# A change to a kernel

A Trainium2 kernel in Tile. Each change is traced through the code before it is run; then its result is given, and at the end why.

## The inputs

From the reference program:

~~~python
D_MODEL = 1024
BATCH = 1
SEQ = 256
DEPTH = 2
HEAD_DIM = 64
NSA_HEADS = 8
NSA_KV_GROUPS = 2
NSA_HPG = NSA_HEADS // NSA_KV_GROUPS
MOBA_HEADS = 8
CMP_STRIDE = 16
CMP_LEN = 2 * CMP_STRIDE
CMP_HIDDEN = 128
SEL_BLOCK = 64
SEL_TOPK = 16
WINDOW = 512
MOBA_BLOCK = 256
MOBA_TOPK = 3
Q_CHUNK = 128
ROPE_THETA = 10000.0
D_FF = -(-8 * D_MODEL // (3 * 256)) * 256
NEG = -1e30
FORCE_SCORE = 1e4
NSA_QW = NSA_HEADS * HEAD_DIM
NSA_KVW = NSA_KV_GROUPS * HEAD_DIM
NSA_GATEW = NSA_HEADS * 3
MOBA_W = MOBA_HEADS * HEAD_DIM
BRANCH_GATEW = 2 * D_MODEL
IN_SPLITS = (NSA_QW, NSA_KVW, NSA_KVW, NSA_KVW, NSA_KVW, NSA_KVW, NSA_KVW, NSA_GATEW, MOBA_W, MOBA_W, MOBA_W, BRANCH_GATEW)
IN_COLS = NSA_QW + 6 * NSA_KVW + NSA_GATEW + 3 * MOBA_W + BRANCH_GATEW
kernel_name = "nsa_moba_gated_hybrid_trunk"
_drawn_inputs = setup_inputs
def setup_inputs(seed: int = 0) -> dict:
    key = jax.random.key(seed)
    ks = jax.random.split(key, 24)
    def nrm(k, shape, s):
        return jax.random.normal(k, shape, jnp.float32) * s
    L, D, DH = DEPTH, D_MODEL, HEAD_DIM
    positions = (jnp.arange(SEQ, dtype=jnp.int32)[None, :] +
                 jax.random.randint(ks[2], (BATCH, 1), 0, 1024, dtype=jnp.int32)).astype(jnp.int32)
    return {
        "x": nrm(ks[0], (BATCH, SEQ, D), 1.0),
        "c": nrm(ks[1], (BATCH, D), 1.0),
        "positions": positions,
        "w_ada": nrm(ks[3], (L, D, 6 * D), 0.5 * D ** -0.5),
        "b_ada": nrm(ks[4], (L, 6 * D), 0.02),
        "norm_mix": 1.0 + nrm(ks[5], (L, D), 0.02),
        "norm_ffn": 1.0 + nrm(ks[6], (L, D), 0.02),
        "w_in": nrm(ks[7], (L, D, IN_COLS), D ** -0.5),
        "nsa_q_gain": 1.0 + nrm(ks[8], (L, DH), 0.02),
        "nsa_k_gain": 1.0 + nrm(ks[9], (L, DH), 0.02),
        "nsa_cmp_pe": nrm(ks[10], (L, CMP_LEN, DH), 0.1),
        "nsa_cmp_k_w1": nrm(ks[11], (L, CMP_LEN * DH, CMP_HIDDEN), (CMP_LEN * DH) ** -0.5),
        "nsa_cmp_k_w2": nrm(ks[12], (L, CMP_HIDDEN, DH), CMP_HIDDEN ** -0.5),
        "nsa_cmp_v_w1": nrm(ks[13], (L, CMP_LEN * DH, CMP_HIDDEN), (CMP_LEN * DH) ** -0.5),
        "nsa_cmp_v_w2": nrm(ks[14], (L, CMP_HIDDEN, DH), CMP_HIDDEN ** -0.5),
        "moba_q_gain": 1.0 + nrm(ks[15], (L, DH), 0.02),
        "moba_k_gain": 1.0 + nrm(ks[16], (L, DH), 0.02),
        "w_up_nsa": nrm(ks[17], (L, NSA_QW, D), NSA_QW ** -0.5),
        "w_up_moba": nrm(ks[18], (L, MOBA_W, D), MOBA_W ** -0.5),
        "w_out": nrm(ks[19], (L, D, D), D ** -0.5),
        "w_ffn_in": nrm(ks[20], (L, D, 2 * D_FF), D ** -0.5),
        "w_ffn_out": nrm(ks[21], (L, D_FF, D), D_FF ** -0.5),
    }
def setup_inputs(seed=0):
    import zlib
    import numpy as np
    out = dict(_drawn_inputs(seed))
    spreads = {}
    factors = {'norm_mix': 8.0,
     'norm_ffn': 6.443,
     'nsa_q_gain': 8.0,
     'nsa_k_gain': 8.0,
     'nsa_cmp_pe': 8.0,
     'moba_q_gain': 8.0,
     'moba_k_gain': 8.0}
    for name, (base, spread) in spreads.items():
        noise = np.random.default_rng([zlib.crc32(name.encode()), seed]).standard_normal(out[name].shape)
        drawn = base * np.exp(spread * noise) if base else spread * noise
        out[name] = __import__('jax').numpy.asarray(drawn.astype(out[name].dtype))
    for name, factor in factors.items():
        out[name] = (out[name] * factor).astype(out[name].dtype)
    return out
~~~

## The kernel

This version passes the check below. Parts that the changes do not touch are left out, as marked.

~~~python
from contextlib import ExitStack
import concourse.bass as bass
import concourse.tile as tile
from concourse import mybir
from concourse.masks import make_identity
from concourse._compat import with_exitstack
F32 = mybir.dt.float32
F32R = mybir.dt.float32r
BF16 = mybir.dt.bfloat16
I32 = mybir.dt.int32
AF = mybir.ActivationFunctionType
ALU = mybir.AluOpType
AX = mybir.AxisListType
PSUM = bass.MemoryType.PSUM
P = 128
NEG = -1e30
EPS = 1e-6
INV_FREQ = [
    1.0, 0.7498942017555237, 0.5623413324356079, 0.4216965138912201, 0.3162277638912201,
    0.23713736236095428, 0.17782793939113617, 0.1333521455526352, 0.10000000149011612,
    0.07498941570520401, 0.05623412877321243, 0.04216964915394783, 0.03162277862429619,
    0.0237137358635664, 0.017782794311642647, 0.01333521492779255, 0.009999999776482582,
# ... lines 23 to 27 left out
TWO_PI = 6.283185307179586
# ... lines 29 to 32 left out
PHASE = ["start"]
def mark(s):
    PHASE[0] = s
@with_exitstack
def trunk_kernel(ctx, tc, A):
    nc = tc.nc
    L = A["w_in"].shape[0]
    D = A["x"].shape[-1]
    S = A["x"].shape[-2]
    DH = 64
    NT = S // P
    KD = D // P
    DFF = A["w_ffn_out"].shape[1]
    KF = DFF // P
# ... lines 47 to 49 left out
    cp = ctx.enter_context(tc.tile_pool(name="cp", bufs=1))
    xp = ctx.enter_context(tc.tile_pool(name="xp", bufs=1))
    wp = ctx.enter_context(tc.tile_pool(name="wp", bufs=1))
    pc = ctx.enter_context(tc.tile_pool(name="pc", bufs=1))
    tp = ctx.enter_context(tc.tile_pool(name="tp", bufs=1))
    sm = ctx.enter_context(tc.tile_pool(name="sm", bufs=4))
    ps = ctx.enter_context(tc.tile_pool(name="ps", bufs=1, space=PSUM))
    NB = {"acc": 3, "s": 2, "t": 2, "y": 1}
    def bank(tag):
        return ps.tile([P, 512], F32, tag=tag, name="b_" + tag, bufs=NB[tag])
    def piece(dt=F32):
        return pc.tile([P, 512], dt, tag="pc", name="pc", bufs=20)
    def hpiece():
        return pc.tile([P, 512], F32R, tag="hp", name="hp", bufs=8)
    def temp(dt=F32):
        return tp.tile([P, 512], dt, tag="tmp", name="tmp", bufs=6)
    def atemp(dt=F32):
        return tp.tile([P, 512], dt, tag="atmp", name="atmp", bufs=5)
    def small(n, tag, bufs=4):
        return sm.tile([P, n], F32, tag=tag, name=tag, bufs=bufs)
    def v3(t, b):
        return t.rearrange("p (a b) -> p a b", b=b)
    mm = nc.tensor.matmul
    ident = cp.tile([P, P], F32, name="ident")
    make_identity(nc, ident)
    identb = cp.tile([P, P], BF16, name="identb")
    nc.vector.tensor_copy(identb, ident)
    ones = cp.tile([P, P], F32, name="ones")
    nc.vector.memset(ones, 1.0)
    mhalf = cp.tile([P, 1], F32, name="mhalf")
    nc.vector.memset(mhalf, -0.5)
    c_rows = temp()[:KD, :P]
    nc.sync.dma_start(c_rows, A["c"].rearrange("b (k p) -> (b k) p", p=P))
    x = [xp.tile([P, D], F32, name=f"x{t}") for t in range(NT)]
    zb = [cp.tile([P, 512], F32, name=f"zb{i}") for i in range(1)]
    for z in zb:
        nc.gpsimd.memset(z, 0.0)
    th = temp()[:KD, :P]
    nc.scalar.activation(th, c_rows, AF.Tanh, scale=0.5)
    cs = temp()[:KD, :P]
    nc.vector.scalar_tensor_tensor(cs, th, 1.0, c_rows, op0=ALU.add, op1=ALU.mult)
    pb = bank("t")
    nc.tensor.transpose(pb[:, :KD], cs, ident[:KD, :KD])
    cT = cp.tile([P, KD], F32, name="cT")
    nc.vector.tensor_scalar(cT, pb[:, :KD], 0.5, None, op0=ALU.mult)
    norm_rows = temp()[:2 * L * KD, :P]
    pe_rows = temp()[:L * 16, :P]
    normT = cp.tile([P, 2, L, KD], F32, name="normT")
    peT = cp.tile([P, L, 16], F32, name="peT")
    sincos = cp.tile([P, 2, 3, 32], F32, name="sincos")
    nsin = cp.tile([P, 3, 2, 32], F32, name="nsin")
    maskd = cp.tile([P, P], BF16, name="maskd")
    maskc = cp.tile([P, NT, 256], BF16, name="maskc")
    rowv = cp.tile([P, 1], F32, name="rowv")
    def consts_a():
        nc.scalar.dma_start(norm_rows[:L * KD], A["norm_mix"].rearrange("l (k p) -> (l k) p", p=P))
        nc.scalar.dma_start(norm_rows[L * KD:], A["norm_ffn"].rearrange("l (k p) -> (l k) p", p=P))
        b = bank("t")
        nc.tensor.transpose(b[:, :2 * L * KD], norm_rows, ident[:2 * L * KD, :2 * L * KD])
        nc.vector.tensor_copy(normT.rearrange("p a l k -> p (a l k)"), b[:, :2 * L * KD])
    def consts_b():
        nc.scalar.dma_start(pe_rows, A["nsa_cmp_pe"].rearrange("l (j r) d -> (l j) (r d)", r=2))
        posi = cp.tile([P, 3], I32, name="posi")
        nc.gpsimd.memset(posi, 0)
        for t in range(NT):
            nc.scalar.dma_start(posi[:, t:t + 1], pos[t * P:(t + 1) * P].unsqueeze(1))
        pcmp = pos[31:S].unsqueeze(1)
        ncmp = S // 16 - 1
        pcmp = bass.AP(tensor=pos.tensor, offset=pos.offset + 31, ap=[[16, ncmp], [1, 1]])
        for g in range(2):
            nc.scalar.dma_start(posi[g * 32:g * 32 + ncmp, 2:3], pcmp)
        inv = temp()[:, :32]
        iv = A["inv_freq"]
        nc.scalar.dma_start(inv, bass.AP(tensor=iv.tensor, offset=iv.offset, ap=[[0, P], [1, 32]]))
        b = bank("t")
        nc.tensor.transpose(b[:, :L * 16], pe_rows, ident[:L * 16, :L * 16])
        nc.vector.tensor_copy(peT.rearrange("p l j -> p (l j)"), b[:, :L * 16])
        posf = small(3, "posf", 1)
        nc.vector.tensor_copy(posf, posi)
        ang = temp()[:, :96].rearrange("p (a b) -> p a b", b=32)
        kk = temp()[:, :96].rearrange("p (a b) -> p a b", b=32)
        nc.vector.tensor_tensor(ang, posf[:, :, None].to_broadcast([P, 3, 32]),
                                inv[:, None, :].to_broadcast([P, 3, 32]), op=ALU.mult)
        a2 = ang.rearrange("p a b -> p (a b)")
        k2 = kk.rearrange("p a b -> p (a b)")
        MAGIC = 12582912.0
        nc.vector.tensor_scalar(k2, a2, 1.0 / TWO_PI, None, op0=ALU.mult)
        nc.vector.tensor_scalar(k2, k2, MAGIC, None, op0=ALU.add)
        nc.vector.tensor_scalar(k2, k2, -MAGIC, None, op0=ALU.add)
        for c in (C1, C2, C3, C4):
            nc.vector.scalar_tensor_tensor(a2, k2, -c, a2, op0=ALU.mult, op1=ALU.add)
        PIF = 3.1415925
        nc.vector.tensor_scalar(a2, a2, PIF, -PIF, op0=ALU.min, op1=ALU.max)
        nc.scalar.activation(sincos[:, 1].rearrange("p a b -> p (a b)"), a2, AF.Sin)
        nc.vector.tensor_scalar(k2, a2, -1.0, None, op0=ALU.mult)
        nc.vector.tensor_tensor(a2, a2, k2, op=ALU.max)
        nc.vector.tensor_scalar(a2, a2, -1.0, TWO_PI / 4, op0=ALU.mult, op1=ALU.add)
        nc.scalar.activation(sincos[:, 0].rearrange("p a b -> p (a b)"), a2, AF.Sin)
        nc.vector.tensor_scalar(nsin[:, :, 0, :], sincos[:, 1], -1.0, None, op0=ALU.mult)
        nc.vector.tensor_copy(nsin[:, :, 1, :], sincos[:, 1])
        ji = temp(I32)
        nc.gpsimd.iota(ji[:, :P], pattern=[[1, P]], base=0, channel_multiplier=-1)
        nc.vector.tensor_scalar(maskd, ji[:, :P], 0.0, NEG, op0=ALU.is_gt, op1=ALU.mult)
        jc = temp(I32)
        nc.gpsimd.iota(jc.rearrange("p (t h n) -> p t h n", t=NT, h=8),
                       pattern=[[-P, NT], [0, 8], [16, 32]], base=31, channel_multiplier=-1)
        nc.vector.tensor_scalar(maskc.rearrange("p t n -> p (t n)"), jc, 0.0, NEG,
                                op0=ALU.is_gt, op1=ALU.mult)
        pi = small(1, "pi", 1)
        nc.vector.tensor_scalar(pi, ji[:, 0:1], -31.0, None, op0=ALU.is_le)
        nc.vector.tensor_copy(rowv, pi)
    CT, ST = {}, {}
    def rope_tables(l):
        b = bank("t")
        gr = temp()
        for i, nm in enumerate(("nsa_q_gain", "nsa_k_gain", "moba_q_gain", "moba_k_gain")):
# ... lines 166 to 169 left out
        G = gt[:, :256].rearrange("p (a d) -> p a d", d=DH)
        for t in range(3):
            np_, gs_ = (P, slice(0, 4)) if t < 2 else (64, slice(1, 2))
            na = gs_.stop - gs_.start
            ct = cp.tile([P, na, DH], F32, name=f"ct{t}", tag=f"ct{t}")
            st = cp.tile([P, na, DH], F32, name=f"st{t}", tag=f"st{t}")
# ... lines 176 to 185 left out
    WB = {"raw": 3, "hi": 4, "lo": 4}
    def load_raw(srcs, tag="raw"):
        raw = wp.tile([P, 2048], F32, tag=tag, name=tag, bufs=WB[tag])
        for dst, src in srcs:
            nc.sync.dma_start(dst(raw), src)
        return raw
    def load_unit(src, kt, n, split_rows=False):
        w = kt * n
        if split_rows:
            def mk(g):
                return lambda r: r[g * 64:(g + 1) * 64, :w].rearrange("p (k n) -> p k n", k=kt)
# ... lines 197 to 201 left out
        hi = wp.tile([P, 2048], F32R, tag="hi", name="hi", bufs=4)
        lo = wp.tile([P, 2048], F32R, tag="lo", name="lo", bufs=4)
        nc.scalar.activation(hi[:, :w], raw[:, :w], AF.Copy)
        nc.vector.tensor_tensor(lo[:, :w], raw[:, :w], hi[:, :w].bitcast(F32), op=ALU.subtract)
        u.hi = hi[:, :w].rearrange("p (k n) -> p k n", k=kt)
        u.lo = lo[:, :w].rearrange("p (k n) -> p k n", k=kt)
        u.kt, u.n = kt, n
        return u
    def mm3(o, xs, wh, wl, first, last):
        xh, xl = xs
        mm(o, xh, wh, start=first, stop=False)
        mm(o, xh, wl, start=False, stop=False)
        mm(o, xl, wh, start=False, stop=last)
    def proj(o, xs, units):
        n = units[0].n
        seq = [(u, k) for u in units for k in range(u.kt)]
        for i, (u, k) in enumerate(seq):
            mm3(o[:, :n], xs[i], u.hi[:, k], u.lo[:, k], i == 0, i == len(seq) - 1)
    def split_piece(src, scale=None, hp=False):
        hi, lo = (hpiece(), hpiece()) if hp else (piece(F32R), piece(F32R))
        if scale is None:
            nc.scalar.activation(hi, src, AF.Copy)
            nc.vector.tensor_tensor(lo, src, hi.bitcast(F32), op=ALU.subtract)
        else:
            nc.scalar.activation(hi, src, AF.Copy, scale=scale)
            nc.vector.scalar_tensor_tensor(lo, src, scale, hi.bitcast(F32), op0=ALU.mult, op1=ALU.subtract)
        return [(hi[:, j * P:(j + 1) * P], lo[:, j * P:(j + 1) * P]) for j in range(4)]
    ada = {}
    def ada_gen(l):
        r = {}
        ada[l] = r
        for nm in ("sh_m", "A_m", "sh_f", "A_f"):
            r[nm] = cp.tile([P, KD], F32, name=f"{nm}{l}", tag=nm, bufs=2)
        order = [(0, 0), (1, 0), (0, 1), (1, 1), (2, 0), (2, 1), (3, 0), (4, 0), (3, 1), (4, 1), (5, 0), (5, 1)]
        for i, (kind, half) in enumerate(order):
            c0 = kind * D + half * 512
            z = zb[0]
            nc.sync.dma_start(z[0:1, :], A["b_ada"][l:l + 1, c0:c0 + 512])
            acc = tp.tile([P, 512], F32, tag="ada", name="ada", bufs=2)
            for u in range(2):
                raw = load_raw([(lambda r_: r_.rearrange("p (k n) -> p k n", k=4),
                                 A["w_ada"][l, u * 512:(u + 1) * 512, c0:c0 + 512]
                                 .rearrange("(k p) n -> p k n", p=P))],
                               "lo" if l == 0 and i < 2 else "raw")
                for k in range(4):
                    kk = u * 4 + k
                    nc.vector.scalar_tensor_tensor(acc, raw[:, k * 512:(k + 1) * 512], cT[:, kk:kk + 1],
                                                   z if kk == 0 else acc, op0=ALU.mult, op1=ALU.add)
                if u == 0:
                    yield
            b = bank("t")
            ks = slice(half * 4, half * 4 + 4)
            if kind in (2, 5):
                nm = "g_m" if kind == 2 else "g_f"
                if half == 0:
                    r[nm] = tp.tile([P, D], F32, tag="gbc", name="gbc", bufs=1)
                mm(b, ones, acc, start=True, stop=True)
                nc.scalar.activation(r[nm][:, half * 512:(half + 1) * 512], b, AF.Copy)
            else:
                for k in range(4):
                    mm(b[:, k:k + 1], acc[:, k * P:(k + 1) * P], ones[:, 0:1], start=True, stop=True)
                if kind in (0, 3):
                    nc.vector.tensor_copy(r["sh_m" if kind == 0 else "sh_f"][:, ks], b[:, :4])
                else:
                    nm, f = ("A_m", 0) if kind == 1 else ("A_f", 1)
                    nc.vector.scalar_tensor_tensor(r[nm][:, ks], b[:, :4], 1.0, normT[:, f, l, ks],
                                                   op0=ALU.add, op1=ALU.mult)
            yield
    ada_it = {}
    def ada_steps(l, n):
        if l >= L:
            return
        if l not in ada_it:
            ada_it[l] = ada_gen(l)
        pm = PHASE[0]
        mark("ada")
        for _ in range(n):
            next(ada_it[l], None)
        mark(pm)
    def rstd_of(ss, n, mul, add, tag):
        r = small(n, tag)
        nc.vector.tensor_scalar(r, ss, mul, add, op0=ALU.mult, op1=ALU.add)
        nc.gpsimd.tensor_tensor(r, r, mhalf.to_broadcast([P, n]), op=ALU.pow)
        return r
    def h_norm(t):
        xr = [temp(), temp()]
        s2 = small(2, "ssx2")
        ss = small(1, "ssx")
        for i in range(2):
            nc.scalar.activation(xr[i], x[t][:, i * 512:(i + 1) * 512], AF.Square, accum_out=s2[:, i:i + 1])
        nc.vector.tensor_tensor(ss, s2[:, 0:1], s2[:, 1:2], op=ALU.add)
        r = rstd_of(ss, 1, 1.0 / D, EPS, "rx")
        for i in range(2):
            nc.vector.tensor_scalar(xr[i], x[t][:, i * 512:(i + 1) * 512], r, None, op0=ALU.mult)
        return xr
    def h_trans(xr):
        b = bank("t")
        for k in range(4):
            nc.tensor.transpose(b[:, k * P:(k + 1) * P], xr[:, k * P:(k + 1) * P], ident)
        return b
    def h_mod(src, half, Am, SHm):
        h = temp()
        for k in range(4):
            kk = half * 4 + k
            nc.vector.tensor_scalar(h[:, k * P:(k + 1) * P], src[:, k * P:(k + 1) * P], Am[:, kk:kk + 1],
                                    SHm[:, kk:kk + 1], op0=ALU.mult, op1=ALU.add)
        return split_piece(h, hp=True)
    def h_chain(t, Am, SHm):
        pm = PHASE[0]
        mark("hchain")
        xr = h_norm(t)
        res = []
        for half in range(2):
            res += h_mod(h_trans(xr[half]), half, Am, SHm)
        mark(pm)
        return res
    hk = cp.tile([P, 64], F32, name="hk")
    hv = cp.tile([P, 128], F32, name="hv")
    kbd_tok = cp.tile([64, 128], F32, name="kbd_tok")
    vbd = [cp.tile([P, 128], F32, name=f"vbd{u}") for u in range(2)]
    kbd = cp.tile([P, 64], F32, name="kbd")
    for z in (hk, hv, kbd_tok, *vbd):
        nc.gpsimd.memset(z, 0.0)
    def rope(dst, src, nh, ci, t, rows=P):
        s3 = src.rearrange("p (h d) -> p h d", d=DH)
        s4 = src.rearrange("p (h two d) -> p h two d", two=2, d=32)
        tmp = temp()
        n = nh * DH
        ctb = CT[t][:rows, ci, None, :].to_broadcast([rows, nh, DH])
        stb = ST[t][:rows, ci, None, :].rearrange("p o (two d) -> p o two d", two=2).to_broadcast([rows, nh, 2, 32])
        tmp2 = temp()
        nc.vector.tensor_tensor(tmp[:rows, :n].rearrange("p (h d) -> p h d", d=DH), s3, ctb, op=ALU.mult)
        nc.vector.tensor_tensor(tmp2[:rows, :n].rearrange("p (h two d) -> p h two d", two=2, d=32),
                                s4[:, :, ::-1, :], stb, op=ALU.mult)
        return tmp[:rows, :n], tmp2[:rows, :n]
    def sumsq(srcs, n, tag):
        sq = temp()
        o = 0
        for s, w in srcs:
            nc.scalar.activation(sq[:, o:o + w], s, AF.Square)
            o += w
        ss = small(n, tag)
        nc.vector.tensor_reduce(ss, v3(sq[:, :o], DH), op=ALU.add, axis=AX.X)
        return ss
    def part(o, xs, u, k0, first, last):
        for k in range(u.kt):
            mm3(o[:, :u.n], xs[k0 + k], u.hi[:, k], u.lo[:, k], first and k == 0, last and k == u.kt - 1)
    def sublayer_mix(l, h):
        W = A["w_in"][l]
        mark(f"{l}grpA")
        def win(c0, n, kh):
            return load_unit(W[kh * 512:(kh + 1) * 512, c0:c0 + n], 4, n)
        kT, vsw, gates, qaT, rqa = {}, {}, {}, {}, {}
        yaT, ybT = {}, {}
        qbT, kbT, vb, rqb = {}, {}, {}, {}
        E = [atemp(), atemp()]
        def heads_T(src):
            bt = bank("t")
            for p in range(4):
                nc.tensor.transpose(bt[:, p * P:(p + 1) * P], src[:, p * P:(p + 1) * P], ident)
            d = piece()
            nc.scalar.activation(d, bt, AF.Copy)
            return d
        def post_grpA(t, b1, b2):
# ... lines 366 to 385 left out
            v = sm.tile([P, 2, 128], F32, tag="vsw", name="vsw", bufs=2)
# ... lines 387 to 389 left out
            g = sm.tile([P, 24], F32, tag="gates", name="gates", bufs=2)
# ... lines 391 to 401 left out
            kt_ = sm.tile([P, 2, 128], F32, tag="kT", name="kT", bufs=2)
            nc.scalar.activation(kt_.rearrange("p a b -> p (a b)"), bt[:, :256], AF.Copy)
            kT[t] = kt_
        def post_qa(t, b):
            ss = sumsq([(b, 512)], 8, "ss8")
            rqa[t] = rstd_of(ss, 8, 1.0, DH * EPS, "rqa")
            a, c = rope(None, b, 8, 0, t)
            q = temp()
            nc.vector.tensor_tensor(q.rearrange("p (c g d) -> p g c d", c=4, g=2),
                                    a.rearrange("p (g c d) -> p g c d", g=2, c=4),
                                    c.rearrange("p (g c d) -> p g c d", g=2, c=4), op=ALU.add)
            qaT[t] = heads_T(q)
        def post_qb(t, b):
            ss = sumsq([(b, 512)], 8, "ss8")
            rqb[t] = rstd_of(ss, 8, 1.0, DH * EPS, "rqb")
            a, c = rope(None, b, 8, 2, t)
            nc.vector.tensor_tensor(a, a, c, op=ALU.add)
            qbT[t] = heads_T(a)
        def post_kb(t, b):
            ss = sumsq([(b, 512)], 8, "ss8")
            r = rstd_of(ss, 8, 1.0 / DH, EPS, "rkb")
            a, c = rope(None, b, 8, 3, t)
            nc.vector.tensor_tensor(a, a, c, op=ALU.add)
            nc.vector.tensor_tensor(v3(a, DH), v3(a, DH), r[:, :, None].to_broadcast([P, 8, DH]), op=ALU.mult)
            kbT[t] = heads_T(a)
        def post_vb(t, b):
            v = piece()
            nc.scalar.activation(v, b, AF.Copy)
            vb[t] = v
        tg = {}
        def mk_gbr(c):
            def post(t, b):
                g = piece()
                nc.scalar.activation(g, b, AF.Tanh, scale=0.5)
                tg[(c, t)] = g
            return post
        def dense(c0, n, post, label, after=None):
            us = [win(c0, n, 0), win(c0, n, 1)]
            for t in range(NT):
                b = bank("acc")
                for i, u in enumerate(us):
                    mark(f"{l}{label}")
                    part(b, h[t], u, 4 * i, i == 0, i == 1)
                    if i == 1:
                        post(t, b)
                    yield
            if after:
                after()
        def mlp():
            mark(f"{l}mlp")
            for kv, nm in ((0, "k"), (1, "v")):
                raw = load_raw([(lambda r_: r_.rearrange("p (j h) -> p j h", h=128),
                                 A[f"nsa_cmp_{nm}_w1"][l].rearrange("(j p) h -> p j h", p=P))])
                w1 = raw.rearrange("p (j h) -> p j h", h=128)
                w2 = sm.tile([P, DH], F32, tag="w2", name="w2", bufs=2)
                nc.sync.dma_start(w2, A[f"nsa_cmp_{nm}_w2"][l])
                b = bank("s")
                o = b[:, :30].rearrange("p (g i) -> p g i", g=2)
                for j in range(16):
                    Ej = E[j // 8].rearrange("p (c i j) -> p c i j", c=4, j=8)
                    i0 = j // 8
                    mm(o, w1[:, j], Ej[:, kv * 2:kv * 2 + 2, i0:i0 + 15, j % 8], start=(j == 0), stop=(j == 15))
                hx = small(30, "hx", 2)
                nc.scalar.activation(hx, b[:, :30], AF.Copy)
                h2 = small(30, "h2", 2)
                nc.scalar.activation(h2, b[:, :30], AF.Square)
                nc.vector.tensor_scalar(h2, h2, 0.044715, 1.0, op0=ALU.mult, op1=ALU.add)
                nc.vector.tensor_tensor(h2, h2, hx, op=ALU.mult)
                nc.scalar.activation(h2, h2, AF.Tanh, scale=0.7978845608028654)
                nc.vector.scalar_tensor_tensor(h2, h2, 1.0, hx, op0=ALU.add, op1=ALU.mult)
                h23 = h2.rearrange("p (g i) -> p g i", g=2)
                if kv == 0:
                    nc.vector.tensor_scalar(hk.rearrange("p (g i) -> p g i", g=2)[:, :, :15], h23, 0.5, None,
                                            op0=ALU.mult)
                    b = bank("s")
                    mm(b[:64, :64], hk, w2, start=True, stop=True)
                    sq = small(64, "sqc", 1)
                    ss = small(1, "ssc", 1)
                    nc.scalar.activation(sq[:64], b[:64, :64], AF.Square, accum_out=ss[:64])
                    r = small(1, "rc", 1)
                    nc.vector.tensor_scalar(r[:64], ss[:64], 1.0 / DH, EPS, op0=ALU.mult, op1=ALU.add)
                    nc.gpsimd.tensor_tensor(r[:64], r[:64], mhalf[:64], op=ALU.pow)
                    a, c = rope(None, b[:64, :64], 1, 0, 2, rows=64)
                    for g in range(2):
                        pr = slice(g * 32, g * 32 + 32)
                        nc.vector.tensor_tensor(a[pr], a[pr], c[pr], op=ALU.add)
                        nc.vector.tensor_scalar(kbd_tok[pr, g * 64:(g + 1) * 64], a[pr], r[pr], None, op0=ALU.mult)
                    bt = bank("t")
                    nc.tensor.transpose(bt[:, :64], kbd_tok, ident[:64, :64])
                    nc.scalar.activation(kbd, bt[:, :64], AF.Copy)
                else:
                    for u in range(2):
                        nc.vector.tensor_scalar(hv.rearrange("p (u g i) -> p u g i", u=2, g=2)[:, u, :, :15], h23,
                                                0.5, None, op0=ALU.mult)
                    b = bank("s")
                    mm(b[:, :64], hv, w2, start=True, stop=True)
                    for u in range(2):
                        for g in range(2):
                            pr = slice(u * 64 + g * 32, u * 64 + g * 32 + 32)
                            nc.scalar.activation(vbd[u][pr, g * 64:(g + 1) * 64], b[pr, :64], AF.Copy)
        def scores(s, t, nh, qs, ks):
            nk = (t + 1) * P
            for i in range(nh):
                so = s[:, i * nk:(i + 1) * nk]
                if t == 0:
                    mm(so, qs(i), ks(i, 0), start=True, stop=False)
                else:
                    mm(so[:, :P], qs(i), ks(i, 0), start=True, stop=True)
                    mm(so[:, P:], qs(i), ks(i, 1), start=True, stop=False)
                mm(so[:, t * P:], identb, maskd, start=False, stop=True)
        def softmax_T(s, t, nh, rbc, cols, gate):
            nk = (t + 1) * P
            s3 = s[:, :nh * nk].rearrange("p (h k) -> p h k", k=nk)
            nm = small(4, "nm")[:, :nh]
            nc.vector.tensor_reduce(nm, s3, op=ALU.max, axis=AX.X, negate=True)
            nb = small(4, "nb")[:, :nh]
            rbc(nb, nm)
            pt = atemp()
            rs = small(4, "rs")[:, :nh]
            p3 = pt.rearrange("p (h k) -> p h k", h=nh)
            for i in range(nh):
                nc.scalar.activation(p3[:, i], s3[:, i], AF.Exp, bias=nb[:, i:i + 1], scale=cols[i],
                                     accum_out=rs[:, i:i + 1])
            ri = small(4, "ri")[:, :nh]
            nc.vector.reciprocal(ri, rs)
            if gate is not None:
                gate(ri)
            if t == 0:
                nc.vector.tensor_tensor(p3, p3, ri[:, :, None].to_broadcast([P, nh, nk]), op=ALU.mult)
            else:
                for i in range(nh):
                    nc.scalar.activation(p3[:, i], p3[:, i], AF.Copy, scale=ri[:, i:i + 1])
            bt = bank("t")
            for c in range(4):
                nc.tensor.transpose(bt[:, c * P:(c + 1) * P], pt[:, c * P:(c + 1) * P], ident)
            d = atemp()
            nc.scalar.activation(d, bt, AF.Copy)
            return d
        def pb(a):
            return a.rearrange("p (c b) -> p c b", b=2)
        def nsa_cmp(t):
            q = v3(qaT[t], P)
            rq = rqa[t]
            rq_pg = rq.rearrange("p (g c) -> p c g", g=2)
            s = bank("s")
            mm(s[:, :256], identb, maskc[:, t, :], start=True, stop=False)
            for p in range(4):
                mm(s[:, p * 64:(p + 1) * 64], q[:, p], kbd, start=False, stop=(p == 3))
            sc = atemp()
            sc4 = sc[:, :256].rearrange("p (c g n) -> p c g n", g=2, n=32)
            nc.vector.tensor_tensor(sc4, s[:, :256].rearrange("p (c g n) -> p c g n", g=2, n=32),
                                    rq_pg[:, :, :, None].to_broadcast([P, 4, 2, 32]), op=ALU.mult)
            nm = small(8, "nmc", 2)
            sc3 = v3(sc[:, :256], 32)
            nc.vector.tensor_reduce(nm, sc3, op=ALU.max, axis=AX.X, negate=True)
            nc.vector.tensor_tensor(sc3, sc3, nm[:, :, None].to_broadcast([P, 8, 32]), op=ALU.add)
            nc.scalar.activation(sc[:, :256], sc[:, :256], AF.Exp)
            rs = small(8, "rsc", 2)
            nc.vector.tensor_reduce(rs, sc3, op=ALU.add, axis=AX.X)
            nc.vector.reciprocal(rs, rs)
            gt = gates[t].rearrange("p (g c b) -> p c g b", g=2, b=3)
            rs2 = rs.rearrange("p (c g) -> p c g", g=2)
            nc.vector.tensor_tensor(rs2, rs2, gt[:, :, :, 0], op=ALU.mult)
            nc.vector.tensor_tensor(sc3, sc3, rs[:, :, None].to_broadcast([P, 8, 32]), op=ALU.mult)
            bt = bank("t")
            for c in range(2):
                nc.tensor.transpose(bt[:, c * P:(c + 1) * P], sc[:, c * P:(c + 1) * P], ident)
            pcT = sm.tile([P, 256], F32, tag="pcT", name="pcT", bufs=2)
            nc.scalar.activation(pcT, bt[:, :256], AF.Copy)
            return pcT
        def nsa():
            for t in range(NT):
                mark(f"{l}nsa")
                pcT = nsa_cmp(t)
                yield
                q = v3(qaT[t], P)
                rq = rqa[t]
                rqv = rq.rearrange("p (g c) -> p g c", g=2)
                gv = gates[t].rearrange("p (g c b) -> p g c b", g=2, b=3)
                npair = 2 if t == 0 else 1
                nh = 2 * npair
                y = None
                for p0 in range(0, 4, npair):
                    pts = {}
                    for g in range(2):
                        mark(f"{l}nsa")
                        pr = slice(g * 64, g * 64 + 64)
                        s = bank("s")
                        scores(s, t, nh, lambda i: q[pr, p0 + i // 2], lambda i, kt_: kT[kt_][pr, i % 2])
                        def rbc(nb, nm):
                            nc.vector.tensor_tensor(pb(nb), pb(nm),
                                                    rqv[:, g, p0:p0 + npair, None].to_broadcast([P, npair, 2]),
                                                    op=ALU.mult)
                        def gate(ri):
                            nc.vector.tensor_tensor(pb(ri), pb(ri), gv[:, g, p0:p0 + npair, 1:3], op=ALU.mult)
                        cols = [rq[:, g * 4 + p0 + i // 2:g * 4 + p0 + i // 2 + 1] for i in range(nh)]
                        pts[g] = softmax_T(s, t, nh, rbc, cols, gate)
                        yield
                    if y is None:
                        y = bank("y")
                    mark(f"{l}nsa")
                    for p in range(p0, p0 + npair):
                        yo = y[:, p * P:(p + 1) * P]
                        mm(yo, vbd[p % 2], pcT[:, (p // 2) * P:(p // 2 + 1) * P], start=True, stop=False)
                        keys = [(br, kt_) for br in range(2) for kt_ in range(t + 1)]
                        for i, (br, kt_) in enumerate(keys):
                            for g in range(2):
                                pr = slice(g * 64, g * 64 + 64)
                                c = ((p - p0) * 2 + br) * (t + 1) + kt_
                                mm(yo[pr], vsw[kt_][:, br, pr], pts[g][:, c * P:(c + 1) * P],
                                   start=False, stop=(i == len(keys) - 1))
                yaT[t] = split_piece(y)
        def moba():
            for t in range(NT):
                q = v3(qbT[t], P)
                rq = rqb[t]
                npair = 4 if t == 0 else 2
                rqv = rq.rearrange("p (c g) -> p g c", g=2)
                y = None
                for p0 in range(0, 4, npair):
                    pts = {}
                    for g in range(2):
                        mark(f"{l}moba")
                        pr = slice(g * 64, g * 64 + 64)
                        s = bank("s")
                        scores(s, t, npair, lambda i: q[pr, p0 + i], lambda i, kt_: v3(kbT[kt_], P)[pr, p0 + i])
                        def rbc(nb, nm):
                            nc.vector.tensor_tensor(nb, nm, rqv[:, g, p0:p0 + npair], op=ALU.mult)
                        cols = [rq[:, 2 * (p0 + i) + g:2 * (p0 + i) + g + 1] for i in range(npair)]
                        pts[g] = softmax_T(s, t, npair, rbc, cols, None)
                        yield
                    if y is None:
                        y = bank("y")
                    mark(f"{l}moba")
                    for p in range(p0, p0 + npair):
                        for g in range(2):
                            pr = slice(g * 64, g * 64 + 64)
                            hh = 2 * p + g
                            for kt_ in range(t + 1):
                                c = (p - p0) * (t + 1) + kt_
                                mm(y[pr, p * P:(p + 1) * P], vb[kt_][:, hh * 64:(hh + 1) * 64],
                                   pts[g][:, c * P:(c + 1) * P], start=(kt_ == 0), stop=(kt_ == t))
                ybT[t] = split_piece(y)
        rope_tables(l)
        cA = [(512, 512), (1024, 280), (0, 512)]
        if l == 0:
            bs = {(j, t): bank(tg_) for (j, t), tg_ in zip([(j, t) for j in range(3) for t in range(NT)],
                                                          ["acc", "acc", "acc", "y", "s", "s"])}
            for half in range(2):
                if half:
                    ada_steps(0, 4)
                    start_h(1, h)
                mark("0grpA")
                us = [win(c0, n, half) for c0, n in cA]
                for j in range(3):
                    for t in range(NT):
                        part(bs[(j, t)], h[t], us[j], 4 * half, half == 0, half == 1)
                        if half and j == 1:
                            post_grpA(t, bs[(0, t)], bs[(1, t)])
                        if half and j == 2:
                            post_qa(t, bs[(2, t)])
        else:
            u1 = [win(*cA[0], kh) for kh in range(2)]
            u2 = [win(*cA[1], kh) for kh in range(2)]
            for t in range(NT):
                b1 = bank("acc")
                proj(b1, h[t], u1)
                b2 = bank("acc")
                proj(b2, h[t], u2)
                post_grpA(t, b1, b2)
            for _ in dense(0, 512, post_qa, "qa"):
                pass
        mlp()
        def fill():
            yield from dense(1304, 512, post_qb, "qkv_b")
            ada_steps(l, 2)
            yield from dense(1816, 512, post_kb, "qkv_b")
            ada_steps(l, 2)
            yield from dense(2328, 512, post_vb, "qkv_b")
            ada_steps(l, 2)
            for c in range(4):
                yield from dense(2840 + c * 512, 512, mk_gbr(c), "gbr")
                ada_steps(l, 2 if c < 3 else 0)
        F = fill()
        for _ in nsa():
            next(F, None)
        for _ in moba():
            next(F, None)
            next(F, None)
        for _ in F:
            pass
        mark(f"{l}ups")
        un, um = [], []
        wn = A["w_up_nsa"][l].rearrange("(g p d) n -> g d p n", g=2, d=DH)
        for c in range(2):
            cs_ = slice(c * 512, (c + 1) * 512)
            un.append(load_unit([wn[g, :, :, cs_] for g in range(2)], 4, 512, split_rows=True))
            um.append(load_unit(A["w_up_moba"][l][:, cs_], 4, 512))
        mT = []
        for t in range(NT):
            res = []
            for c in range(2):
                ba = bank("acc")
                proj(ba, yaT[t], [un[c]])
                bb = bank("acc")
                proj(bb, ybT[t], [um[c]])
                m1, m2 = temp(), temp()
                nc.vector.scalar_tensor_tensor(m1, tg[(c, t)], 1.0, ba, op0=ALU.add, op1=ALU.mult)
                nc.vector.scalar_tensor_tensor(m2, tg[(2 + c, t)], 1.0, bb, op0=ALU.add, op1=ALU.mult)
                nc.vector.tensor_tensor(m1, m1, m2, op=ALU.add)
                res += split_piece(h_trans(m1), 0.5, hp=True)
            mT.append(res)
        mark(f"{l}wout")
        WO = A["w_out"][l]
        us = {}
# ... lines 717 to 720 left out
        for t in range(NT):
            for c in range(2):
                b = bank("acc")
                proj(b, mT[t], [us[(c, 0)], us[(c, 1)]])
                resid(t, c, b, ada[l]["g_m"])
            hf.append(h_chain(t, ada[l]["A_f"], ada[l]["sh_f"]))
        return hf
    def resid(t, c, b, g):
        cs_ = slice(c * 512, (c + 1) * 512)
        r = temp()
        nc.vector.tensor_tensor(r, b, g[:, cs_], op=ALU.mult)
        nc.vector.tensor_tensor(x[t][:, cs_], x[t][:, cs_], r, op=ALU.add)
    def sublayer_ffn(l, h):
        mark(f"{l}ffn_in")
        W = A["w_ffn_in"][l]
        aT = {t: [] for t in range(NT)}
        c0 = 0
        while c0 < DFF:
            n = min(512, DFF - c0)
            kt = 2048 // n
            ug = [load_unit(W[i * kt * P:(i + 1) * kt * P, c0:c0 + n], kt, n) for i in range(KD // kt)]
            uu = [load_unit(W[i * kt * P:(i + 1) * kt * P, DFF + c0:DFF + c0 + n], kt, n) for i in range(KD // kt)]
            for t in range(NT):
                bg = bank("acc")
                proj(bg, h[t], ug)
                bu = bank("acc")
                proj(bu, h[t], uu)
                th = temp()
                nc.scalar.activation(th[:, :n], bg[:, :n], AF.Silu)
                nc.vector.tensor_tensor(th[:, :n], th[:, :n], bu[:, :n], op=ALU.mult)
                bt = bank("t")
                for k in range(n // P):
                    nc.tensor.transpose(bt[:, k * P:(k + 1) * P], th[:, k * P:(k + 1) * P], ident)
                hi, lo = piece(F32R), piece(F32R)
                nc.scalar.activation(hi[:, :n], bt[:, :n], AF.Copy)
                nc.vector.tensor_tensor(lo[:, :n], bt[:, :n], hi[:, :n].bitcast(F32), op=ALU.subtract)
                aT[t] += [(hi[:, j * P:(j + 1) * P], lo[:, j * P:(j + 1) * P]) for j in range(n // P)]
            if c0 < 1024:
                ada_steps(l, 2)
            else:
                ada_steps(l + 1, 2)
            c0 += n
        mark(f"{l}ffn_out")
        WO = A["w_ffn_out"][l]
        nu = KF // 2
        bs = {(0, 0): bank("s"), (0, 1): bank("s"), (1, 0): bank("y"), (1, 1): bank("acc")}
        def ff(t, i, u):
            for k in range(2):
                kk = 2 * i + k
                for c in range(2):
                    cs_ = slice(c * 512, (c + 1) * 512)
                    mm3(bs[(t, c)], aT[t][kk], u.hi[:, k, cs_], u.lo[:, k, cs_], kk == 0, kk == KF - 1)
        for i in range(nu - 4):
            u = load_unit(WO[i * 256:(i + 1) * 256], 2, D)
# ... lines 775 to 778 left out
        for t in range(NT):
            for i in range(4):
                ff(t, nu - 4 + i, us[i])
            for c in range(2):
                resid(t, c, bs[(t, c)], ada[l]["g_f"])
                if l == L - 1:
                    cs_ = slice(c * 512, (c + 1) * 512)
                    nc.sync.dma_start(out[t * P:(t + 1) * P, cs_], x[t][:, cs_])
            if l < L - 1:
                hn.append(h_chain(t, ada[l + 1]["A_m"], ada[l + 1]["sh_m"]))
        return hn
    xT = {}
    def start_x():
        for t in range(NT):
            nc.sync.dma_start(x[t], x_in[t * P:(t + 1) * P])
        for t in range(NT):
            xr = h_norm(t)
            for half in range(2):
                d = piece()
                nc.scalar.activation(d, h_trans(xr[half]), AF.Copy)
                xT[(t, half)] = d
    def start_h(half, h):
        mark("hchain")
        for t in range(NT):
            h[t] += h_mod(xT[(t, half)], half, ada[0]["A_m"], ada[0]["sh_m"])
    consts_a()
    ada_steps(0, 2)
    start_x()
    ada_steps(0, 2)
    h = [[], []]
    start_h(0, h)
    consts_b()
    for l in range(L):
        h = sublayer_mix(l, h)
        h = sublayer_ffn(l, h)
_INS = ["x", "c", "positions", "w_ada", "b_ada", "norm_mix", "norm_ffn", "w_in",
        "nsa_q_gain", "nsa_k_gain", "nsa_cmp_pe", "nsa_cmp_k_w1", "nsa_cmp_k_w2",
        "nsa_cmp_v_w1", "nsa_cmp_v_w2", "moba_q_gain", "moba_k_gain",
        "w_up_nsa", "w_up_moba", "w_out", "w_ffn_in", "w_ffn_out"]
def kernel(**inputs):
# ... lines 819 to 823 left out
    for name in _INS:
        a = np.ascontiguousarray(inputs[name])
        arrays["in_" + name] = a
        aps[name] = nc.dram_tensor("in_" + name, a.shape, mybir.dt.from_np(a.dtype), kind="ExternalInput").ap()
    arrays["in_inv_freq"] = np.array(INV_FREQ, np.float32)
    aps["inv_freq"] = nc.dram_tensor("in_inv_freq", (32,), F32, kind="ExternalInput").ap()
    shape = tuple(inputs["x"].shape)
    aps["out"] = nc.dram_tensor("out_0", shape, F32, kind="ExternalOutput").ap()
# ... lines 832 to 836 left out
~~~

## The check

Each version is built for the chip and then run in the instruction-level simulator with its race detector on. The run must end, and the outputs must be finite and agree with the reference within bounds. A version can fail by a data race, a semaphore race, a deadlock, NaN or inf, wrong values, a read of memory that it has not written, or a refusal by the build. The simulator fills memory that was never written with NaN and refuses most reads of bytes that still belong to an earlier tile. Tile gives a tile its slot at its first write; tiles of one tag take their slots in the order in which the code first writes them, while other ready work may be reordered; a deadlock over slots is found when the kernel is built. The race detector takes semaphore waits and drains, with what follows from them, as order. Queue order serves between TensorE's matmuls and transposes, except in the row-tile case below; on another engine it does not order a compute instruction's write after an earlier compute instruction's read, whatever the distance. It also counts as data races, when nothing orders them, two engines on one PSUM bank and 32-partition quadrant, reads included; two matmuls from different row tiles of one tiling mode into one bank and quadrant; and two Pool instructions in which different Q7 cores both read or both write the same 16 partitions, the cores being counted from each operand's start partition. A wait on an engine's compute instruction covers its earlier compute instructions. Most reads of SBUF or PSUM bytes last written under another tensor's name are refused, padding included.

## Change 1, to the kernel above

~~~diff
--- before.py
+++ after.py
@@ -81,7 +81,7 @@
     c_rows = temp()[:KD, :P]
     nc.sync.dma_start(c_rows, A["c"].rearrange("b (k p) -> (b k) p", p=P))
     x = [xp.tile([P, D], F32, name=f"x{t}") for t in range(NT)]
-    zb = [cp.tile([P, 512], F32, name=f"zb{i}") for i in range(1)]
+    zb = [cp.tile([P, 512], F32, name=f"zb{i}") for i in range(2)]
     for z in zb:
         nc.gpsimd.memset(z, 0.0)
     th = temp()[:KD, :P]
@@ -232,40 +232,52 @@
         ada[l] = r
         for nm in ("sh_m", "A_m", "sh_f", "A_f"):
             r[nm] = cp.tile([P, KD], F32, name=f"{nm}{l}", tag=nm, bufs=2)
-        order = [(0, 0), (1, 0), (0, 1), (1, 1), (2, 0), (2, 1), (3, 0), (4, 0), (3, 1), (4, 1), (5, 0), (5, 1)]
-        for i, (kind, half) in enumerate(order):
-            c0 = kind * D + half * 512
-            z = zb[0]
-            nc.sync.dma_start(z[0:1, :], A["b_ada"][l:l + 1, c0:c0 + 512])
-            acc = tp.tile([P, 512], F32, tag="ada", name="ada", bufs=2)
+        pairs = [((0, 0), (1, 0)), ((0, 1), (1, 1)), ((2, 0), (2, 1)),
+                 ((3, 0), (4, 0)), ((3, 1), (4, 1)), ((5, 0), (5, 1))]
+        for i, pair in enumerate(pairs):
+            cols = [kind * D + half * 512 for kind, half in pair]
+            accs = []
+            for j, c0 in enumerate(cols):
+                nc.sync.dma_start(zb[j][0:1, :], A["b_ada"][l:l + 1, c0:c0 + 512])
+                accs.append(tp.tile([P, 512], F32, tag="ada", name="ada", bufs=2))
             for u in range(2):
-                raw = load_raw([(lambda r_: r_.rearrange("p (k n) -> p k n", k=4),
-                                 A["w_ada"][l, u * 512:(u + 1) * 512, c0:c0 + 512]
-                                 .rearrange("(k p) n -> p k n", p=P))],
-                               "lo" if l == 0 and i < 2 else "raw")
+                raws = []
+                for j, c0 in enumerate(cols):
+                    src = A["w_ada"][l, u * 512:(u + 1) * 512, c0:c0 + 512].rearrange("(k p) n -> p k n", p=P)
+                    if l == 0 and i == 1:
+                        ws = [piece() for _ in range(4)]
+                        for k in range(4):
+                            nc.sync.dma_start(ws[k], src[:, k, :])
+                    else:
+                        raw = load_raw([(lambda r_: v3(r_, 512), src)], "lo" if l == 0 and i == 0 else "raw")
+                        ws = [raw[:, k * 512:(k + 1) * 512] for k in range(4)]
+                    raws.append(ws)
                 for k in range(4):
                     kk = u * 4 + k
-                    nc.vector.scalar_tensor_tensor(acc, raw[:, k * 512:(k + 1) * 512], cT[:, kk:kk + 1],
-                                                   z if kk == 0 else acc, op0=ALU.mult, op1=ALU.add)
+                    for j in range(2):
+                        nc.vector.scalar_tensor_tensor(accs[j], raws[j][k], cT[:, kk:kk + 1],
+                                                       zb[j] if kk == 0 else accs[j],
+                                                       op0=ALU.mult, op1=ALU.add)
                 if u == 0:
                     yield
-            b = bank("t")
-            ks = slice(half * 4, half * 4 + 4)
-            if kind in (2, 5):
-                nm = "g_m" if kind == 2 else "g_f"
-                if half == 0:
-                    r[nm] = tp.tile([P, D], F32, tag="gbc", name="gbc", bufs=1)
-                mm(b, ones, acc, start=True, stop=True)
-                nc.scalar.activation(r[nm][:, half * 512:(half + 1) * 512], b, AF.Copy)
-            else:
-                for k in range(4):
-                    mm(b[:, k:k + 1], acc[:, k * P:(k + 1) * P], ones[:, 0:1], start=True, stop=True)
-                if kind in (0, 3):
-                    nc.vector.tensor_copy(r["sh_m" if kind == 0 else "sh_f"][:, ks], b[:, :4])
+            for (kind, half), acc in zip(pair, accs):
+                b = bank("t")
+                ks = slice(half * 4, half * 4 + 4)
+                if kind in (2, 5):
+                    nm = "g_m" if kind == 2 else "g_f"
+                    if half == 0:
+                        r[nm] = tp.tile([P, D], F32, tag="gbc", name="gbc", bufs=1)
+                    mm(b, ones, acc, start=True, stop=True)
+                    nc.scalar.activation(r[nm][:, half * 512:(half + 1) * 512], b, AF.Copy)
                 else:
-                    nm, f = ("A_m", 0) if kind == 1 else ("A_f", 1)
-                    nc.vector.scalar_tensor_tensor(r[nm][:, ks], b[:, :4], 1.0, normT[:, f, l, ks],
-                                                   op0=ALU.add, op1=ALU.mult)
+                    for k in range(4):
+                        mm(b[:, k:k + 1], acc[:, k * P:(k + 1) * P], ones[:, 0:1], start=True, stop=True)
+                    if kind in (0, 3):
+                        nc.vector.tensor_copy(r["sh_m" if kind == 0 else "sh_f"][:, ks], b[:, :4])
+                    else:
+                        nm, f = ("A_m", 0) if kind == 1 else ("A_f", 1)
+                        nc.vector.scalar_tensor_tensor(r[nm][:, ks], b[:, :4], 1.0, normT[:, f, l, ks],
+                                                       op0=ALU.add, op1=ALU.mult)
             yield
     ada_it = {}
     def ada_steps(l, n):
@@ -455,7 +467,7 @@
                 w1 = raw.rearrange("p (j h) -> p j h", h=128)
                 w2 = sm.tile([P, DH], F32, tag="w2", name="w2", bufs=2)
                 nc.sync.dma_start(w2, A[f"nsa_cmp_{nm}_w2"][l])
-                b = bank("s")
+                b = bank("y")
                 o = b[:, :30].rearrange("p (g i) -> p g i", g=2)
                 for j in range(16):
                     Ej = E[j // 8].rearrange("p (c i j) -> p c i j", c=4, j=8)
@@ -473,7 +485,7 @@
                 if kv == 0:
                     nc.vector.tensor_scalar(hk.rearrange("p (g i) -> p g i", g=2)[:, :, :15], h23, 0.5, None,
                                             op0=ALU.mult)
-                    b = bank("s")
+                    b = bank("y")
                     mm(b[:64, :64], hk, w2, start=True, stop=True)
                     sq = small(64, "sqc", 1)
                     ss = small(1, "ssc", 1)
@@ -493,7 +505,7 @@
                     for u in range(2):
                         nc.vector.tensor_scalar(hv.rearrange("p (u g i) -> p u g i", u=2, g=2)[:, u, :, :15], h23,
                                                 0.5, None, op0=ALU.mult)
-                    b = bank("s")
+                    b = bank("y")
                     mm(b[:, :64], hv, w2, start=True, stop=True)
                     for u in range(2):
                         for g in range(2):
@@ -571,9 +583,6 @@
             return pcT
         def nsa():
             for t in range(NT):
-                mark(f"{l}nsa")
-                pcT = nsa_cmp(t)
-                yield
                 q = v3(qaT[t], P)
                 rq = rqa[t]
                 rqv = rq.rearrange("p (g c) -> p g c", g=2)
@@ -597,9 +606,10 @@
                         cols = [rq[:, g * 4 + p0 + i // 2:g * 4 + p0 + i // 2 + 1] for i in range(nh)]
                         pts[g] = softmax_T(s, t, nh, rbc, cols, gate)
                         yield
+                    mark(f"{l}nsa")
                     if y is None:
+                        pcT = nsa_cmp(t)
                         y = bank("y")
-                    mark(f"{l}nsa")
                     for p in range(p0, p0 + npair):
                         yo = y[:, p * P:(p + 1) * P]
                         mm(yo, vbd[p % 2], pcT[:, (p // 2) * P:(p // 2 + 1) * P], start=True, stop=False)
@@ -649,7 +659,7 @@
                                                           ["acc", "acc", "acc", "y", "s", "s"])}
             for half in range(2):
                 if half:
-                    ada_steps(0, 4)
+                    ada_steps(0, 2)
                     start_h(1, h)
                 mark("0grpA")
                 us = [win(c0, n, half) for c0, n in cA]
@@ -674,14 +684,14 @@
         mlp()
         def fill():
             yield from dense(1304, 512, post_qb, "qkv_b")
-            ada_steps(l, 2)
+            ada_steps(l, 1)
             yield from dense(1816, 512, post_kb, "qkv_b")
-            ada_steps(l, 2)
+            ada_steps(l, 1)
             yield from dense(2328, 512, post_vb, "qkv_b")
-            ada_steps(l, 2)
+            ada_steps(l, 1)
             for c in range(4):
                 yield from dense(2840 + c * 512, 512, mk_gbr(c), "gbr")
-                ada_steps(l, 2 if c < 3 else 0)
+                ada_steps(l, 1 if c < 3 else 0)
         F = fill()
         for _ in nsa():
             next(F, None)
@@ -756,9 +766,9 @@
                 nc.vector.tensor_tensor(lo[:, :n], bt[:, :n], hi[:, :n].bitcast(F32), op=ALU.subtract)
                 aT[t] += [(hi[:, j * P:(j + 1) * P], lo[:, j * P:(j + 1) * P]) for j in range(n // P)]
             if c0 < 1024:
-                ada_steps(l, 2)
+                ada_steps(l, 1)
             else:
-                ada_steps(l + 1, 2)
+                ada_steps(l + 1, 1)
             c0 += n
         mark(f"{l}ffn_out")
         WO = A["w_ffn_out"][l]
@@ -802,9 +812,9 @@
         for t in range(NT):
             h[t] += h_mod(xT[(t, half)], half, ada[0]["A_m"], ada[0]["sh_m"])
     consts_a()
-    ada_steps(0, 2)
+    ada_steps(0, 1)
     start_x()
-    ada_steps(0, 2)
+    ada_steps(0, 1)
     h = [[], []]
     start_h(0, h)
     consts_b()
~~~

### Trace

**1. Hunks in diff order.**
- `zb` grows from one `[P, 512]` F32 tile to two, 2048 more bytes per partition in `cp`.
- `ada_gen` walks 6 pairs instead of 12 items: two `ada` accumulators, two weight loads per `u`, `lo` slots for layer 0 pair 0, 16 `pc` tiles for layer 0 pair 1, two `t` banks per pair.
- Three `mlp` banks move from tag `s` (2) to tag `y` (1).
- `nsa` loses the early `nsa_cmp` and one yield per `t`; `nsa_cmp(t)` now runs after the first two softmaxes.
- `ada_steps` counts are halved everywhere.

**2. Space.** In bytes per partition:
- `wp` 11×8192 = 90112; `pc` 40960; `hp` 16384; `tmp` 12288; `atmp` 10240; `ada` 4096; `gbc` 4096; `x` 8192. Sum 186368.
- `cp` printed, with both `zb`: 16000. Running 202368.
- `sm` large tags (`vsw`, `kT`, `pcT`, `gates`, `w2`): 6848. Running 209216.
- `sm` small tags, padded to 32 bytes: about 2432. Running 211648.

The Trainium skill's SBUF page gives about 208 KiB usable, about 212,800 bytes, so about 1,200 bytes remain for the unprinted tags of `post_grpA` and `rope_tables`. A tag of up to eight columns with four buffers costs 128 bytes, so nine would fit. This fits on the printed lines but stays a residual risk.

**3. Are the generator's counts still right?** Each pair has two yields, 12 segments in all. Layer 0: 1 before `start_x`, 1 after, 2 at `half == 1`, 6 in `fill`, 2 in the FFN at `c0` 0 and 512. Total 12.
- After two segments `sh_m` and `A_m` columns 0:4 exist, before `start_h(0, h)`. After four, columns 4:8 exist, before `start_h(1, h)`.
- `fill` completes pairs 2, 3 and 4: `g_m`, `A_f`, `sh_f`, before `w_out`.
- DFF is 2816, so `c0` takes six values; four are at or above 1024. Layer 1 gets four segments there, covering both halves of `A_m` and `sh_m` before `h_chain`, then 6 and 2.
- Pair 5 fills `g_f` before the residual. `gbc` has one slot, and `g_m`'s last read in `resid` precedes `g_f`'s first write. No value is missing.

**4. Is the pair arithmetic right?** At `kk == 0` each chain starts from `zb[j]`: row 0 is the bias, the other rows come from the memset. `for z in zb` clears both tiles. Later trips use `accs[j]`. The weight `raws[j][k]` is rows `(u*4+k)*128 + p`, matching `cT[:, kk]`. `v3(r_, 512)` gives `[P, 4, 512]`, the shape of `src`; `src[:, k, :]` is `[P, 512]`, the shape of a piece. The matmul against ones sums partitions and the bias once. Operands are SBUF F32 starting at partition 0, so the Vector engine's quadrant warning does not apply. The next bias DMA rewrites `zb[j]` after its `kk == 0` reader, a dependency Tile tracks.

**5. Can the load and accumulator tags lock?** The two `ada` tiles are first written in creation order and end at their matmuls, before the next pair writes. Pair 0 of layer 0 uses four `lo` tiles in four slots, all read by the accumulations. Other pairs need two of three `raw` slots per segment, consumed before the yield. The four matmuls into `b[:, k:k+1]` use distinct columns and accumulate nothing, so a cleared written-bit costs nothing. Two `t` banks serve the two results. No cycle follows.

**6. Do 16 new pieces exhaust `pc`?** Before them only four `xT` pieces exist: 4 + 16 = 20, exactly the slots. The accumulations release the 16, and `start_h(1, h)` releases the last `xT`. The next pieces, from `post_qa`, come after both. No wait closes on itself.

**7. Does the FFN already need 24 pieces?** Six chunks × two `t` × two gives 24 against 20. The resolution is that `ff` on the first chunk is ready while the last four pieces wait, and reading `kk` 0 to 3 frees four. Could the last ada segment block those `ff` calls? Its two `raw` slots are freed by accumulations that need no `t` bank; its waiting `t` results feed only the later `h_chain`. The printed `ff` loads can advance. Lines 775 to 778 are left out, and the change does not touch them.

**8. Bank `y` in `mlp`.** In layer 0 `bs[(1, 1)]` holds `y` until `post_grpA(1, ...)`, emitted before `mlp()`. Each `mlp` tile's readers (`hx`, `h2`; then `sq` and `rope`; then the `vbd` copies) precede the next tile's first write in code. The last is read before `nsa` takes `y`. One slot suffices, and Tile's release orders PE against the readers.

**9. Does `moba` still find its data after fewer yields?** `nsa` yields 4 + 8 = 12 times. Each `dense` yields four times, so twelve pulls finish `qb`, `kb` and `vb`: pull 12 runs `post(1, b)` for `vb` before its yield. `qbT`, `kbT` and `vb` are therefore complete when `moba` starts. It is exact, with no shortage. `moba` pulls 12 more of 28, and `for _ in F` drains four.

Piece order then is `qa` 2, `qb` 2, `ya0` 2, `kb` 2, `vb` 2, `ya1` 2, `tg` 2, `yb0` 2, `tg` 4, making 20. `yb1` takes the slots of `qa`, dead since `nsa`; the last `tg` pair takes slots dead after `moba`, such as one of `qb`.

**10. Late `nsa_cmp`.** Is an `atmp` slot lacking? Live are `pts[0]`, `pts[1]` and `sc`, with both `pt` ending at their transposes: at most five tiles. `fill` takes none. `E` may hold its two slots until `mlp` finishes, but `mlp` needs no `atmp`. The score banks are read by the exponentials before `nsa_cmp` needs `s`. `pcT` is assigned once per `t`, because `y` is reset to `None`, and survives later `p0`. It is written before the first `mm(yo, vbd[p % 2], pcT...)`, and `vbd` and `kbd` come from the earlier `mlp()`.

**11. Weighing.** No race, missing value or slot cycle was found. The riskiest new access is `moba`'s read of `vb[1]` after exactly twelve pulls, closed by `post(t, b)` standing before `yield` in `dense`. The remaining doubt is the roughly 1.2 KiB of SBUF left for unprinted small tiles. The forecast is that the version passes.

Verdict before the run: it passes the check (chance of passing: 85 in 100).

### Result

The version passed the check.

## Why change 1 passed

A near version read memory that it had not written, or went out of bounds:

~~~text
RuntimeError: Attempt to read data for sbuf tensor A_f0_131 (id: 36) accessed memory that's uninitialized
~~~

From that version to this one:

~~~diff
--- before.py
+++ after.py
@@ -692,5 +692,5 @@
             for c in range(4):
                 yield from dense(2840 + c * 512, 512, mk_gbr(c), "gbr")
-                ada_steps(l, 1 if c in (0, 2) else 0)
+                ada_steps(l, 1 if c < 3 else 0)
         F = fill()
         for _ in nsa():
@@ -766,6 +766,6 @@
                 nc.vector.tensor_tensor(lo[:, :n], bt[:, :n], hi[:, :n].bitcast(F32), op=ALU.subtract)
                 aT[t] += [(hi[:, j * P:(j + 1) * P], lo[:, j * P:(j + 1) * P]) for j in range(n // P)]
-            if c0 == 0:
-                ada_steps(l, 3)
+            if c0 < 1024:
+                ada_steps(l, 1)
             else:
                 ada_steps(l + 1, 1)
~~~

The tightest place is the generator's schedule. Pair `((3, 1), (4, 1))` writes columns 4:8 of `A_f` and `sh_f` only after its second accumulation, in segment 10. The first reader is `h_chain(t, ada[l]["A_f"], ada[l]["sh_f"])` at the end of `sublayer_mix`, before any FFN step.

The passing version issues 1 + 1 + 2 segments before the projections resume, then 3 + 3 in `fill` through `ada_steps(l, 1 if c < 3 else 0)`: 10 in layer 0, with none to spare. The two steps under `if c0 < 1024:` then finish pair `((5, 0), (5, 1))`, whose `g_f` is read last.

The near version had `1 if c in (0, 2) else 0`, so `fill` gave five and the total was 9. Segment 9 ends at the `u == 0` yield, leaving those columns unwritten. Its `ada_steps(l, 3)` reached 12, but after `h_chain`. `h_mod` therefore read `Am[:, kk:kk + 1]` for `kk` 4 to 7, which fits the message's `A_f0_131` as uninitialized; the exact instruction is likely, as the message does not name it. In layer 1 its five early steps plus five also made 10, which fits the 0 in the name.

The rule comes from the message and the check: for most reads, memory must be written before it is read.

On a chip. No chip run of this version is shown, and a pass in the simulator leaves that open.

The trace in hindsight. Step 3 decided it: four segments plus six in `fill` complete pairs 2, 3 and 4 before `w_out`. It did not say that 10 is the exact need.

Step 5 is false in "Other pairs need two of three `raw` slots per segment": layer 0's pair 1 uses no `raw`, but eight `piece()` tiles per segment, as step 6 counts.

Step 2 could not total the unprinted tags of `post_grpA` and `rope_tables`, and step 7's loads rest partly on lines left out; the pass settles both space and slots for this build. Step 11 is false in "`moba`'s read of `vb[1]` after exactly twelve pulls": twelve pulls do complete `vb`, but `moba` first reads `vb[1]` at `t == 1`, after eight more pulls of its own, so that read has slack. The near version shows that the tight read was that of `A_f`.

To carry over. When a generator that emits work is regrouped and its step calls are spread elsewhere, count per layer the steps issued before each first reader of what it writes, since a correct total can still arrive after that reader.
